# A change to a kernel

A Trainium2 kernel in raw Bass. Each change is traced through the code before it is run; then its result is given, and at the end why.

## The inputs

From the reference program:

~~~python
D_MODEL = 2048
BATCH = 1
SEQ = 512
DEPTH = 1
DEC_BATCH = 1
DEC_SEQ = 32
PAST_LEN = 128
CHUNK = 64
Q_BLOCK = 128
EPS = 1e-6
NEG_INF = -1e30
N_MOD = 6
MLA_HEADS = 8
QK_NOPE = 128
QK_ROPE = 64
V_HEAD = 128
KV_LORA = 512
ROPE_THETA = 10000.0
FOX_HEADS = 8
FOX_HEAD_DIM = 128
FORGET_BIAS_INIT = 2.0
PEER_HEADS = 8
N_KEYS = 128
N_EXPERTS = N_KEYS * N_KEYS
PEER_QDIM = 256
PEER_TOPK = 16
PEER_BLOCK = 128
MLA_Q_COLS = MLA_HEADS * (QK_NOPE + QK_ROPE)
FOX_COLS = FOX_HEADS * FOX_HEAD_DIM
SPLIT_0 = MLA_Q_COLS
SPLIT_1 = SPLIT_0 + KV_LORA
SPLIT_2 = SPLIT_1 + QK_ROPE
SPLIT_3 = SPLIT_2 + 3 * FOX_COLS
SPLIT_4 = SPLIT_3 + FOX_HEADS
SPLIT_5 = SPLIT_4 + D_MODEL
IN_COLS = SPLIT_5 + D_MODEL
kernel_name = "mla_fox_peer_streaming_encoder_step"
_drawn_inputs = setup_inputs
def setup_inputs(seed: int = 0) -> dict:
    key = jax.random.key(seed)
    ks = jax.random.split(key, 32)
    nrm = lambda k, shape, sc: jax.random.normal(k, shape, jnp.float32) * sc
    d = D_MODEL
    return {
        'x_prompt': nrm(ks[0], (BATCH, SEQ, d), 1.0),
        'x_sample': nrm(ks[1], (DEC_BATCH, DEC_SEQ, d), 1.0),
        'c_prompt': nrm(ks[2], (BATCH, d), 1.0),
        'c_sample': nrm(ks[3], (DEC_BATCH, d), 1.0),
        'cache_mla_latent': nrm(ks[4], (DEPTH, DEC_BATCH, PAST_LEN, KV_LORA), 1.0),
        'cache_mla_krope': nrm(ks[5], (DEPTH, DEC_BATCH, PAST_LEN, QK_ROPE), 1.0),
        'cache_fox_k': nrm(ks[6], (DEPTH, DEC_BATCH, PAST_LEN, FOX_HEADS, FOX_HEAD_DIM), 1.0),
        'cache_fox_v': nrm(ks[7], (DEPTH, DEC_BATCH, PAST_LEN, FOX_HEADS, FOX_HEAD_DIM), 1.0),
        'cache_fox_logf': jax.nn.log_sigmoid(nrm(ks[8], (DEPTH, DEC_BATCH, PAST_LEN, FOX_HEADS), 1.0) + FORGET_BIAS_INIT),
        'w_ada': nrm(ks[9], (DEPTH, d, N_MOD * d), 0.5 * d ** -0.5),
        'b_ada': nrm(ks[10], (DEPTH, N_MOD * d), 0.02),
        'norm1_g': 1.0 + nrm(ks[11], (DEPTH, d), 0.02),
        'w_in': nrm(ks[12], (DEPTH, d, IN_COLS), d ** -0.5),
        'fox_fbias': FORGET_BIAS_INIT + nrm(ks[13], (DEPTH, FOX_HEADS), 0.5),
        'kv_norm_g': 1.0 + nrm(ks[14], (DEPTH, KV_LORA), 0.02),
        'w_ukv': nrm(ks[15], (DEPTH, KV_LORA, MLA_HEADS * (QK_NOPE + V_HEAD)), KV_LORA ** -0.5),
        'w_o_mla': nrm(ks[16], (DEPTH, MLA_HEADS * V_HEAD, d), (MLA_HEADS * V_HEAD) ** -0.5),
        'w_o_fox': nrm(ks[17], (DEPTH, FOX_COLS, d), FOX_COLS ** -0.5),
        'w_out': nrm(ks[18], (DEPTH, d, d), d ** -0.5),
        'norm2_g': 1.0 + nrm(ks[19], (DEPTH, d), 0.02),
        'peer_wq': nrm(ks[20], (DEPTH, d, PEER_HEADS * PEER_QDIM), d ** -0.5),
        'peer_keys1': nrm(ks[21], (DEPTH, N_KEYS, PEER_QDIM // 2), (PEER_QDIM // 2) ** -0.5),
        'peer_keys2': nrm(ks[22], (DEPTH, N_KEYS, PEER_QDIM // 2), (PEER_QDIM // 2) ** -0.5),
        'peer_u': nrm(ks[23], (DEPTH, N_EXPERTS, d), d ** -0.5),
        'peer_v': nrm(ks[24], (DEPTH, N_EXPERTS, d), 1.0),
        'final_g': 1.0 + nrm(ks[25], (d,), 0.02),
    }
def setup_inputs(seed=0):
    import zlib
    import numpy as np
    out = dict(_drawn_inputs(seed))
    spreads = {}
    factors = {'cache_mla_krope': 2.912,
     'cache_fox_logf': 20.399,
     'norm1_g': 2.987,
     'kv_norm_g': 2.995,
     'final_g': 7.396,
     'norm2_g': 2.872}
    for name, (base, spread) in spreads.items():
        noise = np.random.default_rng([zlib.crc32(name.encode()), seed]).standard_normal(out[name].shape)
        drawn = base * np.exp(spread * noise) if base else spread * noise
        out[name] = __import__('jax').numpy.asarray(drawn.astype(out[name].dtype))
    for name, factor in factors.items():
        out[name] = (out[name] * factor).astype(out[name].dtype)
    return out
~~~

## The kernel

This version passes the check below. Parts that the changes do not touch are left out, as marked.

~~~python
import numpy as np
import concourse.bass as bass
from concourse import mybir
from contextlib import ExitStack
D, TP, TS, PAST = 2048, 512, 32, 128
T = TP + TS
P = 128
KC = D // P
NH, HD, ROPE, LORA = 8, 128, 64, 512
NKEY = T + PAST
QT = TP // P
NT = QT + 1
HALF = T // 2
# ... lines 14 to 19 left out
PH, NK, TOPK = 8, 128, 16
SLOTS = PH * TOPK
RING = 4
FB = 8
GR = 4
N_MOD = 6 * KC
ADA_A = 2 * KC
# ... lines 27 to 37 left out
DN = 3
TD = DN * P
NB = B_UT + NK * NK // P
S_AT = [(2, 0), (3, 0), (2, 128), (4, 0), (3, 256)]
S_W = [128 * (t + 1) for t in range(QT)] + [TS + PAST]
P_AT = [0, 128, 384, 768, 1280]
P_W = P_AT[-1] + S_W[-1]
# ... lines 45 to 47 left out
def rows(t):
    return P if t < QT else TS
# ... lines 50 to 57 left out
def build(nc, wstream, x_t, c_t, c_rows, b_ada, g1, g2, kvg, final_g, fbias, lat_cache, kr_cache, kf_cache, vf_cache,
          logf_cache, keys, peer_u, peer_v, aug_ones, consts, outs):
    F32, U32 = mybir.dt.float32, mybir.dt.uint32
    ACT, ALU, AX = mybir.ActivationFunctionType, mybir.AluOpType, mybir.AxisListType
# ... lines 62 to 66 left out
    with ExitStack() as ctx:
        def sb(name, shape, dt=F32):
            return ctx.enter_context(nc.sbuf_tensor(name, shape, dt))
        def sem(name):
            return ctx.enter_context(nc.semaphore(name))
        ring = sb("ring", [P, RING, D])
        hreg = sb("hreg", [P, KC, T])
        oreg = sb("oreg", [P, KC, T])
# ... lines 75 to 84 left out
        def area(name, w, p=P):
            return arena[0:p, offs[name]:offs[name] + w]
        v_tok = area("v", CW_A).rearrange("p (t c) -> p t c", t=6)
        lat_tok = arena[:, 0:NT * LORA].rearrange("p (t c) -> p t c", t=NT)
        latT = area("latT", 4 * NKEY).rearrange("p (k t) -> p k t", k=4)
# ... lines 90 to 98 left out
        prob = area("prob", P_W)
# ... lines 100 to 130 left out
        late = sb("late", [P, 2 * D])
        crow = late.rearrange("p (g n) -> p g n", g=2)
        fgb = late[:, 0:D]
        krT = sb("krT", [ROPE, NKEY])
# ... lines 135 to 137 left out
        kvgb = sb("kvgb", [P, LORA])
        keyT = sb("keyT", [P, 2, NK])
        cT = sb("cT", [P, KC, 2])
        bad = sb("bad", [P, N_MOD])
        g1T = sb("g1T", [P, KC])
        g2T = sb("g2T", [P, KC])
        mod = sb("mod", [P, N_MOD, 2])
        cf = sb("cf", [P, KC, 2])
        rstd = sb("rstd", [P, T])
        stat = sb("stat", [P, 4, NT])
# ... lines 148 to 153 stand in the diff
        idx8 = sb("idx8", [P, 4, GR], U32)
        got = sb("got", [P, 2, GR])
        stage = sb("stage", [P, 2, TD])
# ... lines 157 to 159 left out
        NS = TP * SLOTS // P + TS * SLOTS // P
        SL = NT * SLOTS
        experts = late[:, D:D + SL].bitcast(U32)
        at_dot = late[:, D + SL:D + 2 * SL].bitcast(U32)
        gates = late[:, D + 2 * SL:D + 3 * SL]
        gsum = sb("gsum", [P, NT * PH])
        wts = sb("wts", [P, NS])
        pb = [ctx.enter_context(nc.psum_tensor(f"pb{i}", [P, 512], F32)) for i in range(8)]
# ... lines 168 to 177 stand in the diff
        out_s = sem("out_s")
        sq_ok, ssq_ok, var_ok, rstd_ok = sem("sq_ok"), sem("ssq_ok"), sem("var_ok"), sem("rstd_ok")
        silu_ok = sem("silu_ok")
        ada_ok, row_ok, col_ps, col_ok = sem("ada_ok"), sem("row_ok"), sem("col_ps"), sem("col_ok")
        cf_ok, hn_ok, h_ok, h_half = sem("cf_ok"), sem("hn_ok"), sem("h_ok"), sem("h_half")
        tokm = sem("tokm")
        tokm_ev = sem("tokm_ev")
        lat_ss, lat_rs, lat_ok = sem("lat_ss"), sem("lat_rs"), sem("lat_ok")
# ... lines 186 to 192 stand in the diff
        rope_in, rope_ok = sem("rope_in"), sem("rope_ok")
        krt_ps, krt_ok = sem("krt_ps"), sem("krt_ok")
        s_ok, mx_ok, exp_ok, prob_ok = sem("s_ok"), sem("mx_ok"), sem("exp_ok"), sem("prob_ok")
# ... lines 196 to 200 left out
        q_ok, sc_ps, sc_ok = sem("q_ok"), sem("sc_ps"), sem("sc_ok")
# ... lines 202 to 213 left out
        ht_ps, ht_ok = sem("ht_ps"), sem("ht_ok")
# ... lines 215 to 218 left out
        block = ctx.enter_context(nc.Block())
        UB_MLA = 2
        UB_FOX = UB_MLA + 6 * NH
# ... lines 222 to 232 stand in the diff
            with sp.Fori(0, NB // RING) as i:
                for r in range(RING):
                    sp.wait_ge(w_used[r], i + 1)
                    sp.dma_start(ring[:, r, :], wstream[i * RING + r]).then_inc(w_in[r], 16)
            for b in range(NB // RING * RING, NB):
                sp.wait_ge(w_used[b % RING], b // RING + 1)
                sp.dma_start(ring[:, b % RING, :], wstream[b]).then_inc(w_in[b % RING], 16)
        @block.tensor
        def _(pe):
            def mm(out, lhsT, rhs, start=True, stop=True):
                return nc.tensor.matmul(out, lhsT, rhs, start=start, stop=stop)
            def tr(out, in_):
                p = in_.shape[0]
                return nc.tensor.transpose(out, in_, ident[0:p, 0:p])
            def blk(base, j, i=0, per=4):
                b = base + j
                pe.wait_ge(w_in[b % RING], 16 * (b // RING + 1) + 16 * (per // RING) * i)
                return b % RING
            def used(ins, slot):
                ins.then_inc(w_used[slot], 1)
            def ada_row(base, j, i, ps):
                s = blk(base, j, i)
                for k in range(KC):
                    last = mm(ps, cT[:, k, :], ring[:, s, k * P:(k + 1) * P], k == 0, k == KC - 1)
                last.then_inc(ada_ok, 1)
                pe.drain().then_inc(w_used[s], 1)
            def ada_cols(n, blocks, batch, ps):
                pe.wait_ge(row_ok, blocks)
                pe.wait_ge(col_ok, batch)
                for j in range(n):
                    last = mm(ps[:, 2 * j:2 * j + 2], mrow[:, j, :], ident[0:2, 0:2])
                last.then_inc(col_ps, 1)
            def sumsq():
# ... lines 266 to 276 stand in the diff
                    sumsq()
            def token_major(base, nblk, bank0, tiles, lhs, kper, first):
                for c in range(nblk):
                    s = blk(base, c)
                    for kk in range(kper):
# ... lines 282 to 284 left out
                        for t in tiles:
                            m = rows(t) if t < 5 else P
                            last = mm(pb[bank0 + t][0:m, :], lhs(k, t), ring[:, s, kk * 512:(kk + 1) * 512],
                                      k == 0, k == nblk * kper - 1)
                    used(last, s)
            def h_tile(k, t):
                return hreg[:, k, t * P:t * P + rows(t)]
# ... lines 292 to 308 stand in the diff
                for c in range(4):
                    last = tr(pb[t][:, c * P:c * P + m], lat_tok[0:m, t, c * P:(c + 1) * P])
                last.then_inc(latT_ps, 1)
            pe.wait_ge(logf_ok, 1)
            band = cn["band"]
            pe.wait_ge(rope_in, 2)
# ... lines 315 to 317 left out
            mm(pb[6][0:NH, PAST:PAST + TS], logf[0:TS, 4, :], band[0:TS, 0:TS], False, True).then_inc(cum_ps, 1)
            pe.wait_ge(latT_ok, NT)
            pe.wait_ge(cache_in, 16)
            pe.wait_ge(frow_ok, 1)
# ... lines 322 to 330 left out
            pe.wait_ge(f_z, 1)
            for t in range(NT):
                last = tr(pb[7][0:rows(t), t * ROPE:(t + 1) * ROPE], krT[:, t * P:t * P + rows(t)])
            last.then_inc(krt_ps, 1)
            pe.wait_ge(tokm_ev, 12)
            pe.wait_ge(krt_ok, 1)
            def project(s, lhs, m, src, width, unit0, i, per, ready=False):
                for hf in range(2):
                    u = unit0 + hf
                    pe.wait_ge(proj_free[hf], u // 2 + (per // 2) * i)
                    for k in range(src.shape[1]):
                        if ready and hf == 0:
                            pe.wait_ge(h_ok, KC + k + 1)
                        last = mm(pb[hf][0:m, 0:width], lhs(k), src[:, k, hf * width:(hf + 1) * width],
                                  k == 0, k == src.shape[1] - 1)
                    last.then_inc(proj, 1)
                return last
            def scores_mla(g):
# ... lines 349 to 351 left out
                for t in range(NT):
# ... lines 353 to 356 left out
                    last = mm(pb[b][0:m, c:c + S_W[t]], qr[:, q], krT[:, ks], False, True)
                last.then_inc(s_ok, 1)
            def scores_fox(g, h):
# ... lines 360 to 362 left out
                for t in range(NT):
                    m, (b, c) = rows(t), S_AT[t]
                    q = slice(t * P, t * P + m)
                    if t < QT:
                        mm(pb[b][0:m, c:c + S_W[t]], qn[:, q], kn[:, 0:S_W[t]], True, False)
                        last = mm(pb[b][0:m, c:c + S_W[t]], aug_q[:, q], aug_k[:, 0:S_W[t]], False, True)
                    else:
# ... lines 370 to 372 left out
                        last = mm(pb[b][0:m, c + TS:c + TS + PAST], aug_q[:, q], aug_k[:, T:NKEY], False, True)
                last.then_inc(s_ok, 1)
            def weighted_values(g):
                pe.wait_ge(prob_ok, g + 1)
                pe.wait_ge(o_ok, g + 1)
                def pt(bank, col, kt):
                    for t in range(kt, QT):
                        last = tr(pb[bank][:, col + (t - kt) * P:col + (t - kt + 1) * P],
# ... lines 381 to 398 left out
            def proj_mla(i):
                s = blk(B_MLA, 2, i)
                last = project(s, lambda k: ring[:, s, k * P:(k + 1) * P], P, hreg, HALF, UB_MLA, i, 6)
# ... lines 402 to 423 left out
            def proj_fox(i):
                s = blk(B_FOX, 2, i)
                project(s, lambda k: ring[:, s, k * P:(k + 1) * P], P, hreg, HALF, UB_FOX, i, 4)
                pe.drain().then_inc(w_used[s], 1)
                s2 = blk(B_FOX, 3, i)
                project(s2, lambda k: ring[:, s2, k * P:(k + 1) * P], P, hreg, HALF, UB_FOX + 2, i, 4)
                pe.drain().then_inc(w_used[s2], 1)
            def keys_out(h):
                pe.wait_ge(o_ok, NH + h + 1)
                for t in range(NT):
                    m = rows(t)
                    o = pb[5][0:m, t * P:(t + 1) * P] if t < QT else pb[6][0:m, 0:P]
                    last = tr(o, kn[:, t * P:t * P + m])
                last.then_inc(kt_ps, 1)
# ... lines 438 to 452 left out
            with pe.Fori(0, KC) as i:
                def unit(hf, q, s, off, src, k0, n):
                    for k in range(n):
                        last = mm(pb[4 * hf + q][:, 0:HALF], ring[:, s, off + k * P:off + (k + 1) * P],
# ... lines 457 to 462 left out
                pe.drain().then_inc(w_used[sf], 1)
                so = blk(B_MERGE, 2, i)
                for hf in range(2):
                    unit(hf, 2, so, 0, oreg, 0, NH)
                    unit(hf, 3, so, NH * P, oreg, NH, NH)
                pe.drain().then_inc(w_used[so], 1)
                sm = blk(B_MERGE, 3, i)
                for hf in range(2):
                    unit(hf, 0, sm, 0, hreg, 0, KC).then_inc(mg_ps, 1)
# ... lines 472 to 478 stand in the diff
                    project(s, lambda k: ring[:, s, k * P:(k + 1) * P], P, merged, HALF, UB_OUT + 2 * j, i, 4)
                    pe.drain().then_inc(w_used[s], 1)
            pe.wait_ge(sq_ok, 2)
# ... lines 482 to 484 left out
            pe.wait_ge(small_in, 16 * NSMALL)
            with pe.Fori(0, KC // 4) as i:
                for j in range(4):
                    s = blk(B_WQ, j, i)
                    project(s, lambda k: ring[:, s, k * P:(k + 1) * P], P, hreg, HALF, UB_WQ + 2 * j, i, 8, j == 0)
                    pe.drain().then_inc(w_used[s], 1)
                    pe.wait_ge(q_ok, 4 * i + j + 1)
                    pe.wait_ge(sc_ok, 4 * i + j + 1)
                    for t in range(NT):
                        m = rows(t)
                        o = pb[2][0:m, t * P:(t + 1) * P] if t < QT else pb[3][0:m, 0:P]
                        last = mm(o, qn_peer[:, t * P:t * P + m], keyT[:, j % 2, :])
                    last.then_inc(sc_ps, 1)
            def gate2_rows(g):
                for k in range(KC):
                    c = 4 + k // 4
                    last = mm(pb[c][:, (k % 4) * P:(k % 4 + 1) * P],
                              mod[:, 5 * KC + k, g:g + 1].to_broadcast([P, P]), ident)
                last.then_inc(g2_ps, 1)
            def tokens_of(src, t, m, s):
                for k in range(KC):
                    last = tr(pb[4 + k // 4][0:m, (k % 4) * P:(k % 4 + 1) * P], src[:, k, t * P:t * P + m])
                last.then_inc(s, 1)
            def dense(t0, t1):
                with pe.Fori(t0, t1) as i:
                    for j in range(4):
                        s = blk(B_UT, j, i)
                        pe.wait_ge(a_free[j], i + 1)
                        for k in range(KC):
                            last = mm(pb[j][:, 0:TD], ring[:, s, k * P:(k + 1) * P], hreg[:, k, 0:TD], k == 0, k == KC - 1)
# ... lines 515 to 527 stand in the diff
                pe.wait_ge(acc_free, n)
                if t == QT:
                    gate2_rows(1)
                    pe.wait_ge(g2_ok, 2)
                tokens_of(oreg, t, rows(t), x2t_ps)
            pe.wait_ge(acc_ok, 1)
            for c in range(4):
                last = mm(pb[c][0:TS, :], cn["stack"][:, 0:TS], accs[NT - 1][:, c * 512:(c + 1) * 512])
            last.then_inc(sum_ps, 1)
        @block.scalar
        def _(act):
            def a(out, in_, fn=ACT.Copy, **kw):
# ... lines 540 to 561 stand in the diff
                    for g, cols in enumerate((slice(0, TP), slice(TP, T))):
                        a(hreg[:, k, cols], hreg[:, k, cols], ACT.Identity, scale=cf[:, k, g:g + 1],
                          bias=mod[:, scale0 + k, g:g + 1]).then_inc(*((h_ok, 1) if g else (h_half, 1)))
            def copy_rows(n, blocks, batch, src):
                act.wait_ge(col_ps, batch)
# ... lines 567 to 577 stand in the diff
                a(lat_tok[0:m, t, :], pb[t][0:m, :], ACT.Square, accum_out=stat[0:m, 0, t:t + 1])
            act.drain().then_inc(lat_ss, 1)
            def rope_copy(bank, unit, kf, u):
                act.wait_ge(proj, u)
                act.wait_ge(rope_ok, kf)
                a(rope_x, pb[bank][0:ROPE, 0:HALF])
                a(rope_r[0:32, :], pb[bank][32:64, 0:HALF])
# ... lines 585 to 591 stand in the diff
            act.wait_ge(f_z, 1)
            a(fw[:, 2, :], fw[:, 1, :], ACT.Exp, scale=-1.0)
            act.drain()
            a(fw[:, 3, :], fw[:, 2, :], ACT.Ln, bias=1.0)
            act.drain().then_inc(f_l, 1)
            for t in range(NT):
                act.wait_ge(latT_ps, t + 1)
                m = rows(t)
                a(latT[:, :, t * P:t * P + m], pb[t][:, :].rearrange("p (c t) -> p c t", c=4)[:, :, 0:m]).then_inc(latT_ok, 1)
# ... lines 601 to 619 left out
            def copy_pt(g):
                act.wait_ge(pt_ps, 3 * g + 1)
                act.wait_ge(pv_ok, g + 1)
                act.wait_ge(aug_st, 64)
# ... lines 624 to 636 left out
            def evict_mla(i):
                act.wait_ge(s_ok, i)
                for hf in range(2):
                    act.wait_ge(proj, UB_MLA + hf + 1 + 6 * i)
                    a(qn[:, hf * HALF:(hf + 1) * HALF], pb[hf][:, 0:HALF]).then_inc(proj_free[hf], 1)
                for hf in range(2):
                    rope_copy(hf, 0, 2 + 2 * i + hf, UB_MLA + 2 + hf + 1 + 6 * i)
                    act.drain().then_inc(proj_free[hf], 1)
                    act.drain().then_inc(rope_in, 1)
# ... lines 646 to 663 left out
            def evict_fox(i):
                act.wait_ge(s_ok, NH + i)
                act.wait_ge(kt_ps, i)
                for hf in range(2):
                    act.wait_ge(proj, UB_FOX + hf + 1 + 4 * i)
                    a(qn[:, hf * HALF:(hf + 1) * HALF], pb[hf][:, 0:HALF], scale=SC_FOX).then_inc(proj_free[hf], 1)
                for hf in range(2):
                    act.wait_ge(proj, UB_FOX + 2 + hf + 1 + 4 * i)
                    a(kn[:, hf * HALF:(hf + 1) * HALF], pb[hf][:, 0:HALF]).then_inc(proj_free[hf], 1)
# ... lines 673 to 693 left out
            with act.Fori(0, KC) as i:
                for hf in range(2):
                    act.wait_ge(mg_ps, 2 * i + hf + 1)
                    act.wait_ge(mg_free[hf], i + 1)
                    a(sg[:, 2 * hf, :], pb[4 * hf][:, 0:HALF], ACT.Sigmoid)
# ... lines 699 to 705 stand in the diff
            with act.Fori(0, KC // 4) as i:
                for j in range(4):
                    n = 4 * i + j
                    for hf in range(2):
                        act.wait_ge(proj, UB_WQ + 2 * j + hf + 1 + 8 * i)
                        a(qn_peer[:, hf * HALF:(hf + 1) * HALF], pb[hf][:, 0:HALF]).then_inc(proj_free[hf], 1)
# ... lines 712 to 716 left out
                    act.drain().then_inc(sc_ok, 1)
            def dense_out(i, first=False):
                for j in range(4):
                    act.wait_ge(a_ps, 4 * i + j + 1)
                    if not first or j >= 2:
                        act.wait_ge(a_st[j % 2], 32 * i + 16 * (j // 2))
                    a(stage[:, j % 2, :], pb[j][:, 0:TD]).then_inc(a_free[j], 1)
                    act.wait_ge(a_free[j], i + 2)
                    act.dma_start(dots_dram[bass.ds(P * (4 * i + j), P), :], stage[:, j % 2, :]).then_inc(a_st[j % 2], 16)
            def to_sbuf(dst, banks, m):
                for c in range(4):
                    a(dst[0:m, c * 512:(c + 1) * 512], pb[banks + c][0:m, :])
# ... lines 729 to 745 stand in the diff
                dense_out(i)
            def gelu(n, c0, w):
                act.wait_ge(dot_ok, n + 1)
                a(wts[:, c0:c0 + w], wts[:, c0:c0 + w], ACT.Gelu).then_inc(gelu_ok, 1)
            gelu(0, (QT - 1) * SLOTS, SLOTS)
            gelu(1, QT * SLOTS, TS)
            with act.Fori(D1, NK // 4) as i:
                dense_out(i)
            def dots_in(c):
                with act.Fori(c * CH // FB, (c + 1) * CH // FB) as i:
                    for lap in range(2):
                        act.wait_ge(ss_in[lap], 16 * GR * (i + 1))
                        a(wts[:, bass.ds(FB * i + GR * lap, GR)], got[:, lap, :]).then_inc(ss_free[lap], 1)
                act.drain().then_inc(dot_ok, 1)
                gelu(2 + c, c * CH, CH)
            def finish(n, t):
# ... lines 762 to 766 left out
                a(stat[0:m, 1, t:t + 1], stat[0:m, 1, t:t + 1], ACT.Sqrt).then_inc(y_rs2, 1)
                act.wait_ge(y_ok, n + 1)
                dst = y_p[0, t * P:(t + 1) * P, :] if t < QT else y_s[0, :, :]
# ... lines 770 to 777 stand in the diff
                    act.wait_ge(y_ok, NT - 1)
                    to_sbuf(g2b, 4, P)
                    act.drain().then_inc(g2_ok, 1)
# ... lines 781 to 783 left out
        @block.vector
        def _(dve):
            v = nc.vector
            def mod_out(n, batch, idx, ps):
                dve.wait_ge(col_ps, batch + 2)
                v.tensor_tensor(mod[:, bass.ds(idx, n), :], ps.rearrange("p (n g) -> p n g", g=2),
                                bad[:, bass.ds(idx, n)].rearrange("p (n o) -> p n o", o=1).to_broadcast([P, n, 2]),
                                ALU.add).then_inc(col_ok, 1)
            def mod_blocks(base, js, i, idx):
                for q, j in enumerate(js):
                    b = base + j
                    sl = b % RING
                    dve.wait_ge(w_in[sl], 16 * (b // RING + 1) + 16 * i)
# ... lines 797 to 801 left out
                    v.tensor_tensor_reduce(out=ring[:, sl, :], in0=ring[:, sl, :], in1=crow[:, 1, :], scale=1.0, scalar=0.0,
                                           op0=ALU.mult, op1=ALU.add, accum_out=msum[:, q, 1:2]).then_inc(w_used[sl], 1)
                dve.drain()
                n = len(js)
                v.reduce_sum(msum[:, 0:n, 0:1].rearrange("p n o -> p (n o)"), part[:, 0:n, :], AX.X)
                dve.drain()
# ... lines 808 to 845 stand in the diff
            v.reciprocal(stat[:, 1, :], stat[:, 1, :])
            dve.drain().then_inc(lat_rs, 1)
            def rotate(dst, hf, n):
                dve.wait_ge(rope_in, n)
                cols = slice(hf * HALF, (hf + 1) * HALF)
                v.tensor_tensor(rope_x, rope_x, cn["cos"][0:ROPE, cols], ALU.mult)
                v.tensor_tensor(rope_r, rope_r, cn["sin"][0:ROPE, cols], ALU.mult)
# ... lines 853 to 857 left out
            dve.wait_ge(f_ps, 1)
# ... lines 859 to 866 left out
            dve.drain().then_inc(f_z, 1)
            dve.wait_ge(lat_rs, 2)
            for t in range(NT):
                m = rows(t)
                v.scalar_tensor_tensor(lat_tok[0:m, t, :], pb[t][0:m, :], stat[0:m, 1, t:t + 1], kvgb[0:m, :],
                                       ALU.mult, ALU.mult).then_inc(lat_ok, 1)
            dve.wait_ge(f_l, 1)
# ... lines 874 to 878 left out
            dve.drain().then_inc(logf_ok, 1)
            dve.wait_ge(cum_ps, 1)
# ... lines 881 to 884 left out
            dve.drain().then_inc(frow_ok, 1)
# ... lines 886 to 924 left out
            with dve.Fori(0, KC) as i:
                mod_blocks(B_MERGE, (1,), i, 4 * KC + i)
                for hf in range(2):
                    dve.wait_ge(sig_ok, 2 * i + hf + 1)
                    s0, s1 = sg[:, 2 * hf, :], sg[:, 2 * hf + 1, :]
                    v.tensor_tensor(s0, s0, pb[4 * hf + 2][:, 0:HALF], ALU.mult)
                    v.tensor_tensor(s1, s1, pb[4 * hf + 3][:, 0:HALF], ALU.mult)
# ... lines 932 to 940 stand in the diff
                        dve.wait_ge(proj, UB_OUT + 2 * j + hf + 1 + 4 * i)
                        parts = [(0, HALF, 0)] if hf == 0 else [(HALF, TP, 0), (TP, T, 1)]
                        for a_, b_, g in parts:
                            xr = oreg[:, bass.ds(2 * i + j, 1), a_:b_].rearrange("p o t -> p (o t)")
                            v.scalar_tensor_tensor(xr, pb[hf][:, a_ - hf * HALF:b_ - hf * HALF],
                                                   mod[:, bass.ds(2 * KC + 2 * i + j, 1), g:g + 1].rearrange("p o g -> p (o g)"),
                                                   xr, ALU.mult, ALU.add)
                        dve.drain().then_inc(proj_free[hf], 1)
                    xr = oreg[:, bass.ds(2 * i + j, 1), :].rearrange("p o t -> p (o t)")
# ... lines 950 to 958 stand in the diff
            def top16(src, rest, val, ind):
                n = len(src)
                for q in range(n):
                    v.max(val[q][:, 0:8], src[q])
                dve.drain()
                for q in range(n):
                    v.max_index(ind[q][:, 0:8], val[q][:, 0:8], src[q])
# ... lines 966 to 975 left out
            with dve.Fori(0, PH // 2) as i:
                for b in range(2):
                    h = 2 * i + b
                    dve.wait_ge(sc_ok, 4 * i + 2 * b + 3)
# ... lines 980 to 1029 left out
            def dot_products(n, t, q0, trips, off):
                dve.wait_ge(ht_ok, n + 1)
                with dve.Fori(q0, q0 + trips) as i:
                    for e in range(FB):
                        r, lap = e % GR, e // GR
                        dve.wait_ge(g_in[r], 32 * i + 16 * (lap + 1))
                        v.tensor_tensor_reduce(out=vring[:, r, :], in0=vring[:, r, :], in1=h2_tok[n], scale=1.0, scalar=0.0,
                                               op0=ALU.mult, op1=ALU.add, accum_out=dots[:, e:e + 1]).then_inc(g_used[r], 1)
# ... lines 1038 to 1050 left out
            def values(n, q0, trips, off):
                acc = accs[n]
                with dve.Fori(q0, q0 + trips) as i:
                    for e in range(FB):
                        r, lap = e % GR, e // GR
                        dve.wait_ge(g_in[r], 32 * i + 16 * (lap + 1))
                        v.scalar_tensor_tensor(acc, vring[:, r, :], wts[:, bass.ds(FB * (i + off) + e, 1)], acc, ALU.mult, ALU.add)
                        dve.drain().then_inc(g_used[r], 1)
            def finish(n, t):
# ... lines 1060 to 1085 left out
                v.scalar_tensor_tensor(y[0:m, :], y[0:m, :], st, fgb[0:m, :], ALU.mult, ALU.mult).then_inc(y_ok, 1)
            late = (QT - 1) * TRIP
# ... lines 1088 to 1092 left out
            values(0, q, h, late - q)
            weights(1, QT * SLOTS, TS)
            clear(NT - 1)
            values(NT - 1, q + h, TRIP_S, late + TRIP - q - h)
            values(0, q + h + TRIP_S, AHEAD, late - q - TRIP_S)
            finish(0, QT - 1)
# ... lines 1099 to 1109 stand in the diff
        def _(pool):
            g = nc.gpsimd
            pool.sem_inc(rt_used, 2)
            for s in w_used + mg_free + g_used + a_free + ss_free + [sc_ok, col_ps, col_ok, o_ok, pv_ok]:
# ... lines 1114 to 1117 left out
            pool.wait_ge(logf_ok, 1)
            pool.dma_start(lf_p[0, 0].rearrange("(t p) h -> p t h", p=P), logf[:, 0:QT, :]).then_inc(out_s, 16)
            pool.dma_start(lf_s[0, 0], logf[0:TS, QT, :]).then_inc(out_s, 16)
            pool.wait_ge(frow_ok, 1)
            pool.dma_start(aug_q_dram[:, 0, :], frow[:, 0, 0:T]).then_inc(aug_st, 16)
            pool.dma_start(aug_k_dram[:, 1, :], frow[:, 1, :]).then_inc(aug_st, 16)
            pool.dma_start(aug_q_dram[:, 1, :], aug_ones[:, 0:T]).then_inc(aug_st, 16)
            pool.dma_start(aug_k_dram[:, 0, :], aug_ones).then_inc(aug_st, 16)
            pool.wait_ge(krt_ok, 1)
            pool.dma_start(kr_p[0, 0].rearrange("(t p) d -> p t d", p=P), ktok[:, 0:QT, 0:ROPE]).then_inc(out_s, 16)
            pool.dma_start(kr_s[0, 0], ktok[0:TS, QT, 0:ROPE]).then_inc(out_s, 16)
# ... lines 1129 to 1145 left out
            pool.wait_ge(aug_st, 64)
            kfp_o = kf_p[0, 0].rearrange("(t p) h d -> p t h d", p=P)
            with pool.Fori(0, NH) as i:
                pool.wait_ge(s_ok, NH + i)
                pool.sem_inc(pool_on, 1)
                pool.dma_start(aug_q, aug_q_dram[bass.ds(i, 1)].rearrange("o r t -> (o r) t")).then_inc(aug_in, 16)
                pool.dma_start(aug_k, aug_k_dram[bass.ds(i, 1)].rearrange("o r t -> (o r) t")).then_inc(aug_in, 16)
# ... lines 1153 to 1155 left out
                pool.dma_start(kfp_o[:, :, bass.ds(i, 1), :].rearrange("p t o d -> p t (o d)"), ktok[:, 0:QT, :]).then_inc(kt_out, 16)
                pool.dma_start(kf_s[0, 0, :, bass.ds(i, 1), :].rearrange("s o d -> s (o d)"), ktok[0:TS, QT, :]).then_inc(kt_out, 16)
            pool.wait_ge(route_ok, 1)
            def index(src, c, place, s, n, free=None):
# ... lines 1160 to 1163 left out
                g.tensor_copy(idx, src[:, bass.ds(c, GR)]).then_inc(s, 1)
# ... lines 1165 to 1167 left out
            def gather_row(table, idx, r, n):
                pool.wait_ge(g_used[r], n)
                pool.sem_inc(pool_on, 1)
                g.indirect_dma_start(out=vring[:, r, :], out_offset=None, in_=table,
                                     in_offset=bass.IndirectOffsetOnAxis(ap=idx[:, r:r + 1], axis=0)).then_inc(g_in[r], 16)
            def gather_dot(idx, lap, r):
                g.indirect_dma_start(out=got[:, lap, r:r + 1], out_offset=None, in_=dots_dram.rearrange("e (t o) -> (e t) o", o=1),
                                     in_offset=bass.IndirectOffsetOnAxis(ap=idx[:, r:r + 1], axis=0)).then_inc(ss_in[lap], 16)
            def gathers(table, q, off, dots=()):
                for lap in range(2):
                    rows_ = index(experts, FB * (q + off) + GR * lap, lap, idx_ok[0], 2 * q + lap + 1)
                    share = [(i, l2) for i in dots for l2 in range(2)]
                    share = share[len(dots) * lap:len(dots) * (lap + 1)]
                    at = [(index(at_dot, FB * i + GR * l2, 2 + l2, idx_ok[1], 2 * i + l2 + 1, (ss_free[l2], i + 1)), l2)
                          for i, l2 in share]
                    for r in range(GR):
                        gather_row(table, rows_, r, 2 * q + lap + 1)
                        for idx, l2 in at:
                            gather_dot(idx, l2, r)
            late = (QT - 1) * TRIP
            with pool.Fori(0, TRIP + TRIP_S) as q:
                gathers(peer_u, q, late)
            q0 = TRIP + TRIP_S
            with pool.Fori(q0, q0 + TRIP - AHEAD) as q:
                gathers(peer_v, q, late - q0)
            q1 = q0 + TRIP - AHEAD
            with pool.Fori(q1, q1 + TRIP_S) as q:
                gathers(peer_v, q, late + TRIP - q1)
            for j in range(2):
# ... lines 1197 to 1208 stand in the diff
            pool.wait_ge(kt_out, 32 * NH)
            pool.wait_ge(lat_out, 32)
def kernel(**inp):
    import concourse.bacc as bacc
    from concourse.bass_utils import run_bass_kernel_spmd
    x = {k: np.ascontiguousarray(v) for k, v in inp.items()}
# ... lines 1215 to 1218 left out
    def block(w):
        return w.reshape(-1, P, w.shape[1]).transpose(1, 0, 2).reshape(P, -1)
    def pad(*parts):
        b = np.zeros((P, D), np.float32)
        at = 0
        for p_ in parts:
            b[:, at:at + p_.shape[1]] = p_
            at += p_.shape[1]
        return b
    w_in, w_ada, ukv = x["w_in"][0], x["w_ada"][0], x["w_ukv"][0]
    q_w = HD + ROPE
    o_lat = NH * q_w
    o_kr = o_lat + LORA
    o_fox = o_kr + ROPE
    o_f = o_fox + 3 * NH * HD
    o_gm = o_f + NH
# ... lines 1235 to 1239 left out
    stream = np.empty((NB, P, D), np.float32)
    n = [0]
    def put(b):
        stream[n[0]] = b
        n[0] += 1
    for j in range(ADA_A):
# ... lines 1246 to 1252 stand in the diff
    for h in range(NH):
        put(ada_t(2 * KC + 2 * h))
        put(ada_t(2 * KC + 2 * h + 1))
        put(block(w_in[:, h * q_w:h * q_w + HD]))
        put(pad(block(w_in[:, h * q_w + HD:(h + 1) * q_w]), block(ukv_h[:, h, 0])))
# ... lines 1258 to 1332 left out
~~~

## The check

Each version is built for the chip and then run in the instruction-level simulator with its race detector on. The run must end, and the outputs must be finite and agree with the reference within bounds. A version can fail by a data race, a semaphore race, a deadlock, NaN or inf, wrong values, a read of memory that it has not written, or a refusal by the build. The simulator fills memory that was never written with NaN and refuses most reads of bytes that still belong to an earlier tile.

## Change 1, to the kernel above

~~~diff
--- before.py
+++ after.py
@@ -148,6 +148,7 @@
         fb = sb("fb", [P, NH])
         fw = sb("fw", [P, 6, NT * NH])
         logf = sb("logf", [P, 6, NH])
+        fT = area("prob", T, NH)
         frow = area("probT", 2 * NKEY, NH).rearrange("p (r t) -> p r t", r=2)
         mrow = sb("mrow", [2, 4, P])
         dots = sb("dots", [P, FB])
@@ -168,10 +169,10 @@
         w_in = [sem(f"w_in{r}") for r in range(RING)]
         w_used = [sem(f"w_used{r}") for r in range(RING)]
         small_in = sem("small_in")
-        c_in, cst_in = sem("c_in"), sem("cst_in")
+        c_in, cst_in, bada_in = sem("c_in"), sem("cst_in"), sem("bada_in")
         crow_in, crow_ok, fg_in = sem("crow_in"), sem("crow_ok"), sem("fg_in")
-        x_in = sem("x_in")
-        x_in2 = sem("x_in2")
+        x_in = [sem(f"x_in{k}") for k in range(4)]
+        x_in2 = [sem(f"x_in2_{j}") for j in range(2)]
         cache_in = sem("cache_in")
         kfp_in = sem("kfp_in")
         vfp_in = sem("vfp_in")
@@ -186,7 +187,7 @@
         latT_ps, latT_ok = sem("latT_ps"), sem("latT_ok")
         lat_out = sem("lat_out")
         v_out = sem("v_out")
-        f_ps, f_z, f_l, logf_ok, cum_ps, frow_ok, aug_st = (sem("f_ps"), sem("f_z"), sem("f_l"), sem("logf_ok"),
+        f_in, f_ps, f_z, f_l, logf_ok, cum_ps, frow_ok, aug_st = (sem("f_in"), sem("f_ps"), sem("f_z"), sem("f_l"), sem("logf_ok"),
                                                             sem("cum_ps"), sem("frow_ok"), sem("aug_st"))
         proj = sem("proj")
         proj_free = [sem(f"proj_free{b}") for b in range(2)]
@@ -222,11 +223,13 @@
         UB_OUT = UB_FOX + 4 * NH
         UB_WQ = UB_OUT + 2 * KC
         AD_A = KC // 2
-        NSMALL = 8
+        NSMALL = 7
+        A_PARTS = ((0, ADA_A // 4 - 2), (ADA_A // 4 - 2, ADA_A // 4))
         ORDER = [QT - 1] + list(range(DN)) + [QT]
         D0, D1 = 2, 17
         AHEAD = SLOTS // FB // 4
-        CH = SLOTS // 2
+        CH = FB * AHEAD
+        NCH = SLOTS // CH
         TRIP, TRIP_S = SLOTS // FB, TS * SLOTS // P // FB
         @block.sync
         def _(sp):
@@ -266,11 +269,11 @@
                 for hf in range(2):
                     mm(pb[hf][:, 0:HALF], cn["ones"], rstd[:, hf * HALF:(hf + 1) * HALF]).then_inc(ssq_ok, 1)
             pe.wait_ge(silu_ok, 1)
-            pe.wait_ge(cst_in, 16)
-            for t0 in (0, ADA_A // 8):
-                with pe.Fori(t0, t0 + ADA_A // 8) as i:
+            for t0, t1 in A_PARTS:
+                with pe.Fori(t0, t1) as i:
                     for j in range(4):
                         ada_row(0, j, i, pb[2 + j][0:2, 0:P])
+                    pe.wait_ge(cst_in, 16)
                     ada_cols(4, 4 * i + 4, i + 1, pb[6])
                 if t0 == 0:
                     pe.wait_ge(sq_ok, 1)
@@ -292,17 +295,17 @@
             token_major(B_CKV, CKV, 0, range(NT), h_tile, 4, 0)
             pe.drain().then_inc(tokm, 1)
             s = blk(B_KRF, 0)
+            kf_w = ROPE + NH
             for hf in range(2):
                 for k in range(KC):
-                    last = mm(pb[5 + hf][0:ROPE, 0:HALF], ring[:, s, k * ROPE:(k + 1) * ROPE],
+                    last = mm(pb[5 + hf][0:kf_w, 0:HALF], ring[:, s, k * kf_w:(k + 1) * kf_w],
                               hreg[:, k, hf * HALF:(hf + 1) * HALF], k == 0, k == KC - 1)
                 last.then_inc(proj, 1)
+            pe.drain().then_inc(w_used[s], 1)
+            pe.wait_ge(f_in, 1)
             for t in range(NT):
-                for k in range(KC):
-                    last = mm(pb[7][0:rows(t), t * NH:(t + 1) * NH], h_tile(k, t),
-                              ring[:, s, KC * ROPE + k * NH:KC * ROPE + (k + 1) * NH], k == 0, k == KC - 1)
+                last = tr(pb[7][0:rows(t), t * NH:(t + 1) * NH], fT[:, t * P:t * P + rows(t)])
             last.then_inc(f_ps, 1)
-            pe.drain().then_inc(w_used[s], 1)
             for t in range(NT):
                 pe.wait_ge(lat_ok, t + 1)
                 m = rows(t)
@@ -472,7 +475,6 @@
                 pe.drain().then_inc(w_used[sm], 1)
             for b in range(2):
                 pe.wait_ge(mg_free[b], KC + 1)
-            pe.wait_ge(x_in2, 16)
             with pe.Fori(0, KC // 2) as i:
                 for j in range(2):
                     s = blk(B_OUT, 2 + j, i)
@@ -515,13 +517,17 @@
                         last.then_inc(a_ps, 1)
                         pe.drain().then_inc(w_used[s], 1)
             gate2_rows(0)
+            pe.wait_ge(sc_ok, KC + 1)
+            dense(0, 1)
             pe.wait_ge(g2_ok, 1)
-            for n, t in enumerate((QT - 1, QT)):
-                tokens_of(hreg, t, rows(t), ht_ps)
-                pe.wait_ge(ht_ok, n + 1)
+            tokens_of(hreg, QT - 1, P, ht_ps)
+            dense(1, D0)
+            pe.wait_ge(ht_ok, 1)
+            tokens_of(hreg, QT, TS, ht_ps)
+            dense(D0, D0 + 1)
+            pe.wait_ge(ht_ok, 2)
             tokens_of(oreg, QT - 1, P, x2t_ps)
-            pe.wait_ge(sc_ok, KC + 1)
-            dense(0, NK // 4)
+            dense(D0 + 1, NK // 4)
             for n, t in enumerate(ORDER):
                 if n == 0:
                     continue
@@ -540,22 +546,13 @@
                 return nc.scalar.activation(out, in_, fn, **kw)
             act.dma_start(cT[:, :, :], c_t).then_inc(c_in, 16)
             act.dma_start(cst[:, :], consts).then_inc(cst_in, 16)
-            act.dma_start(oreg[:, :, :], x_t).then_inc(x_in, 16)
-            act.dma_start(bad[:, :], b_ada).then_inc(small_in, 16)
-            act.dma_start(g1T[:, :], g1).then_inc(small_in, 16)
-            act.dma_start(g2T[:, :], g2).then_inc(small_in, 16)
-            act.dma_start(kvgb[:, :], kvg.to_broadcast([P, LORA])).then_inc(small_in, 16)
-            act.dma_start(fb[:, :], fbias.to_broadcast([P, NH])).then_inc(small_in, 16)
-            act.dma_start(keyT[:, :, :], keys).then_inc(small_in, 16)
-            act.dma_start(late[:, :], c_rows.to_broadcast([P, 2 * D])).then_inc(crow_in, 16)
-            act.dma_start(logf[:, 5, :], logf_cache).then_inc(small_in, 16)
-            act.dma_start(krT[:, T:NKEY], kr_cache).then_inc(small_in, 16)
-            act.dma_start(latT[:, :, T:NKEY], lat_cache).then_inc(cache_in, 16)
+            act.dma_start(bad[:, :], b_ada).then_inc(bada_in, 16)
             act.wait_ge(c_in, 16)
             a(cT[:, :, :], cT[:, :, :], ACT.Silu).then_inc(silu_ok, 1)
-            def norm(n, scale0):
+            def root(n):
                 act.wait_ge(var_ok, n + 1)
                 a(rstd[:, :], rstd[:, :], ACT.Sqrt).then_inc(rstd_ok, 1)
+            def norm(n, scale0):
                 with act.Fori(0, KC) as k:
                     act.wait_ge(hn_ok, n * KC + k + 1)
                     act.wait_ge(cf_ok, n + 1)
@@ -567,11 +564,25 @@
                 for j in range(n):
                     act.wait_ge(ada_ok, blocks - n + j + 1 if len(src) > 1 else blocks)
                     a(mrow[:, j, :], src[j] if len(src) > 1 else src[0][:, j * P:(j + 1) * P]).then_inc(row_ok, 1)
-            with act.Fori(0, ADA_A // 4) as i:
+            def rows_trip(i):
                 copy_rows(4, 4 * i + 4, i + 1, [pb[2 + j][0:2, 0:P] for j in range(4)])
+            for i in range(4):
+                rows_trip(i)
+                act.dma_start(oreg[:, 4 * i:4 * i + 4, :], x_t[:, 4 * i:4 * i + 4, :]).then_inc(x_in[i], 16)
+            for dst, src in ((g1T[:, :], g1), (g2T[:, :], g2), (kvgb[:, :], kvg.to_broadcast([P, LORA])),
+                             (fb[:, :], fbias.to_broadcast([P, NH])), (keyT[:, :, :], keys), (logf[:, 5, :], logf_cache),
+                             (krT[:, T:NKEY], kr_cache)):
+                act.dma_start(dst, src).then_inc(small_in, 16)
+            rows_trip(4)
+            act.dma_start(latT[:, :, T:NKEY], lat_cache).then_inc(cache_in, 16)
+            act.dma_start(late[:, :], c_rows.to_broadcast([P, 2 * D])).then_inc(crow_in, 16)
+            rows_trip(5)
+            root(0)
+            with act.Fori(*A_PARTS[1]) as i:
+                rows_trip(i)
+            norm(0, 0)
             act.wait_ge(crow_in, 16)
             a(late[:, :], late[:, :], ACT.Silu).then_inc(crow_ok, 1)
-            norm(0, 0)
             act.wait_ge(tokm, 1)
             for t in range(NT):
                 m = rows(t)
@@ -585,7 +596,10 @@
                 a(rope_r[32:64, :], pb[bank][0:32, 0:HALF])
                 return act.drain()
             for hf in range(2):
-                rope_copy(5 + hf, hf, hf, hf + 1).then_inc(rope_in, 1)
+                rope_copy(5 + hf, hf, hf, hf + 1)
+                a(fT[:, hf * HALF:(hf + 1) * HALF], pb[5 + hf][ROPE:ROPE + NH, 0:HALF])
+                act.drain().then_inc(rope_in, 1)
+            act.drain().then_inc(f_in, 1)
             act.wait_ge(lat_rs, 1)
             a(stat[:, 1, :], stat[:, 1, :], ACT.Sqrt)
             act.drain().then_inc(lat_rs, 1)
@@ -699,7 +713,9 @@
                     a(sg[:, 2 * hf + 1, :], pb[4 * hf + 1][:, 0:HALF], ACT.Sigmoid)
                     act.drain().then_inc(sig_ok, 1)
             act.wait_ge(mg_ps, 2 * KC)
-            act.dma_start(oreg[:, :, :], x_t).then_inc(x_in2, 16)
+            act.dma_start(oreg[:, 0:4, :], x_t[:, 0:4, :]).then_inc(x_in2[0], 16)
+            act.dma_start(oreg[:, 4:KC, :], x_t[:, 4:KC, :]).then_inc(x_in2[1], 16)
+            root(1)
             norm(1, 3 * KC)
             act.dma_start(fgb, final_g.to_broadcast([P, D])).then_inc(fg_in, 16)
             act.wait_ge(s_clear, 1)
@@ -729,17 +745,17 @@
             act.wait_ge(g2_ps, 1)
             to_sbuf(g2b, 4, P)
             act.drain().then_inc(g2_ok, 1)
+            dense_out(0, True)
             act.wait_ge(ht_ps, 1)
             to_sbuf(h2_tok[0], 4, P)
             act.drain().then_inc(ht_ok, 1)
+            with act.Fori(1, D0) as i:
+                dense_out(i)
             act.wait_ge(ht_ps, 2)
             for g in range(4):
                 for c in range(4):
                     a(h2_tok[1][32 * g:32 * g + TS, c * 512:(c + 1) * 512], pb[4 + c][0:TS, :])
             act.drain().then_inc(ht_ok, 1)
-            dense_out(0, True)
-            with act.Fori(1, D0) as i:
-                dense_out(i)
             act.wait_ge(smx_in, 1)
             a(gates[:, :], gates[:, :], ACT.Exp).then_inc(smx_ok, 1)
             with act.Fori(D0, D1) as i:
@@ -770,8 +786,8 @@
                 act.dma_start(dst, accs[n][0:m, :]).then_inc(y_out[n % 2], 16)
             dots_in(0)
             for n, t in enumerate(ORDER):
-                for c in (2 * t + 1, 2 * t + 2):
-                    if 1 <= n <= DN and c < 2 * DN:
+                for c in range(NCH * t + 1, NCH * (t + 1) + 1):
+                    if 1 <= n <= DN and c < NCH * DN:
                         dots_in(c)
                 if t == QT:
                     act.wait_ge(g2_ps, 2)
@@ -808,38 +824,49 @@
                 v.tensor_tensor(mod[:, bass.ds(idx, n), :], msum[:, 0:n, :],
                                 bad[:, bass.ds(idx, n)].rearrange("p (n o) -> p n o", o=1).to_broadcast([P, n, 2]), ALU.add)
                 dve.drain()
-            def norm(n, src, g, scale0):
+            def norm(n):
                 for hf in range(2):
                     dve.wait_ge(ssq_ok, 2 * n + hf + 1)
                     v.tensor_scalar(rstd[:, hf * HALF:(hf + 1) * HALF], pb[hf][:, 0:HALF], 1.0 / D, EPS, ALU.mult, ALU.add)
                 dve.drain()
                 v.reciprocal(rstd[:, :], rstd[:, :])
                 dve.drain().then_inc(var_ok, 1)
-            def norm2(n, src, g, scale0):
+            def scaled(n):
                 dve.wait_ge(rstd_ok, n + 1)
+                with dve.Fori(0, KC) as k:
+                    v.tensor_tensor(hreg[:, bass.ds(k, 1), :].rearrange("p o t -> p (o t)"),
+                                    oreg[:, bass.ds(k, 1), :].rearrange("p o t -> p (o t)"), rstd[:, :], ALU.mult).then_inc(hn_ok, 1)
+            def coefs(g, scale0):
                 v.tensor_scalar(cf[:, :, :], mod[:, scale0:scale0 + KC, :], 1.0, None, ALU.add)
                 dve.drain()
                 v.tensor_tensor(cf[:, :, :], cf[:, :, :], g[:, :].rearrange("p (k o) -> p k o", o=1).to_broadcast([P, KC, 2]), ALU.mult)
                 dve.drain().then_inc(cf_ok, 1)
-                with dve.Fori(0, KC) as k:
-                    v.tensor_tensor(hreg[:, bass.ds(k, 1), :].rearrange("p o t -> p (o t)"),
-                                    src[:, bass.ds(k, 1), :].rearrange("p o t -> p (o t)"), rstd[:, :], ALU.mult).then_inc(hn_ok, 1)
             v.memset(stat[:, :, :], 1.0)
             v.memset(logf[:, 0:5, :], 0.0)
             v.memset(fw[:, :, :], 0.0)
-            dve.wait_ge(x_in, 16)
+            def squares(k):
+                dve.wait_ge(x_in[k], 16)
+                v.tensor_tensor(hreg[:, 4 * k:4 * k + 4, :], oreg[:, 4 * k:4 * k + 4, :], oreg[:, 4 * k:4 * k + 4, :], ALU.mult)
+            for t0, t1 in A_PARTS:
+                if t0 == 0:
+                    for i in range(t1):
+                        if i == 0:
+                            dve.wait_ge(bada_in, 16)
+                        if 1 <= i <= 4:
+                            squares(i - 1)
+                        if i == 5:
+                            dve.drain()
+                            v.reduce_sum(rstd[:, :], hreg[:, :, :].rearrange("p k t -> p t k"), AX.X)
+                            dve.drain().then_inc(sq_ok, 1)
+                        mod_out(4, i, 4 * i, pb[6][:, 0:8])
+                    norm(0)
+                    scaled(0)
+                else:
+                    with dve.Fori(t0, t1) as i:
+                        mod_out(4, i, 4 * i, pb[6][:, 0:8])
+            dve.drain()
             dve.wait_ge(small_in, 16 * NSMALL)
-            v.tensor_tensor(hreg[:, :, :], oreg[:, :, :], oreg[:, :, :], ALU.mult)
-            dve.drain()
-            v.reduce_sum(rstd[:, :], hreg[:, :, :].rearrange("p k t -> p t k"), AX.X)
-            dve.drain().then_inc(sq_ok, 1)
-            for t0 in (0, ADA_A // 8):
-                with dve.Fori(t0, t0 + ADA_A // 8) as i:
-                    mod_out(4, i, 4 * i, pb[6][:, 0:8])
-                if t0 == 0:
-                    norm(0, oreg, g1T, KC)
-            dve.drain()
-            norm2(0, oreg, g1T, KC)
+            coefs(g1T, KC)
             dve.wait_ge(lat_ss, 1)
             v.tensor_scalar(stat[:, 1, :], stat[:, 0, :], 1.0 / LORA, EPS, ALU.mult, ALU.add)
             dve.drain()
@@ -932,9 +959,8 @@
                     dve.drain()
                     v.tensor_tensor(merged[:, bass.ds(i, 1), hf * HALF:(hf + 1) * HALF].rearrange("p o t -> p (o t)"), s0, s1, ALU.add)
                     dve.drain().then_inc(mg_free[hf], 1)
-            dve.wait_ge(x_in2, 16)
             v.memset(rstd[:, :], 0.0)
-            with dve.Fori(0, KC // 2) as i:
+            def add_out(i):
                 mod_blocks(B_OUT, (0, 1), i, 5 * KC + 2 * i)
                 for j in range(2):
                     for hf in range(2):
@@ -950,9 +976,16 @@
                     v.tensor_tensor(hreg[:, 0, :], xr, xr, ALU.mult)
                     dve.drain()
                     v.tensor_tensor(rstd[:, :], rstd[:, :], hreg[:, 0, :], ALU.add)
+            dve.wait_ge(x_in2[0], 16)
+            with dve.Fori(0, 2) as i:
+                add_out(i)
+            dve.wait_ge(x_in2[1], 16)
+            with dve.Fori(2, KC // 2) as i:
+                add_out(i)
             dve.drain().then_inc(sq_ok, 1)
-            norm(1, oreg, g2T, 4 * KC)
-            norm2(1, oreg, g2T, 4 * KC)
+            norm(1)
+            coefs(g2T, 4 * KC)
+            scaled(1)
             dve.wait_ge(proj_free[1], UB_WQ // 2)
             v.memset(s_head[:, :, QT, :, :], 0.0)
             dve.drain().then_inc(s_clear, 1)
@@ -1099,11 +1132,10 @@
             q += TRIP + TRIP_S
             for n in range(1, 1 + DN):
                 clear(n)
-                for hf in range(2):
-                    c = 2 * (n - 1) + hf
+                for c in range(NCH * (n - 1), NCH * n):
                     weights(2 + c, c * CH, CH)
-                    values(n, q, TRIP // 2, c * TRIP // 2 - q)
-                    q += TRIP // 2
+                    values(n, q, AHEAD, c * AHEAD - q)
+                    q += AHEAD
                 finish(n, n - 1)
             finish(NT - 1, QT)
         @block.gpsimd
@@ -1197,12 +1229,11 @@
                 pool.wait_ge(a_st[j], 16 * NK // 2)
             q1 += TRIP_S
             with pool.Fori(0, AHEAD) as i:
-                gathers(peer_v, i + q1, late - q0 - TRIP_S, [2 * i, 2 * i + 1])
+                gathers(peer_v, i + q1, late - q0 - TRIP_S, [i])
             q0 += TRIP + TRIP_S
-            half = TRIP // 2
-            with pool.Fori(0, DN * TRIP - half) as i:
-                gathers(peer_v, i + q0, -q0, [i + half])
-            with pool.Fori(DN * TRIP - half, DN * TRIP) as i:
+            with pool.Fori(0, DN * TRIP - AHEAD) as i:
+                gathers(peer_v, i + q0, -q0, [i + AHEAD])
+            with pool.Fori(DN * TRIP - AHEAD, DN * TRIP) as i:
                 gathers(peer_v, i + q0, -q0)
             pool.wait_ge(out_s, 64)
             pool.wait_ge(v_out, 32)
@@ -1246,7 +1277,7 @@
         put(ada(j))
     for c in range(CKV):
         put(block(w_in[c * 512:(c + 1) * 512, o_lat:o_kr]))
-    put(pad(block(w_in[:, o_kr:o_fox]), block(w_in[:, o_f:o_gm])))
+    put(pad(block(np.concatenate([w_in[:, o_kr:o_fox], w_in[:, o_f:o_gm]], axis=1))))
     ukv_h = ukv.reshape(LORA, NH, 2, HD)
     for c in range(MLAV):
         put(block(ukv_h[:, 4 * c:4 * c + 4, 1].reshape(LORA, 512)))
~~~

### Trace

1. Hunks in order.
- `fT` is a view of the `prob` area, 8 partitions by 544. New semaphores are `bada_in`, `x_in[0..3]`, `x_in2[0..1]` and `f_in`.
- `NSMALL` 8→7; `A_PARTS` = (0,6),(6,8); `CH` = 8·4 = 32; `NCH` = 4.
- PE: ada split at 6, with `cst_in` waited inside the loop. The forget logits come out as partitions 64..71 of pb[5]/pb[6] and are transposed into pb[7]. The `x_in2` wait goes. Dense trips interleave with token transposes.
- ACT: input DMAs spread among ada trips, `norm` split into `root` and `norm`, `fT` copies, `x_in2` halved, dense_out reordered, `dots_in` in quarters.
- DVE: `squares` inside the ada trips; `norm`, `scaled`, `coefs` separated; `add_out` in two loops; `values` in quarters.
- Pool: dot gathers follow the new chunk size. Host: the B_KRF block holds 72 columns per k.

2. Do the ada trips deadlock? `col_ps` and `col_ok` start at 1. Trip 0: ACT waits `col_ps`≥1 and copies four rows; PE waits `row_ok`≥4 and `col_ok`≥1, then makes `col_ps` 2; DVE waits 0+2 and makes `col_ok` 2. DVE trip 1 first runs `squares(0)`, waiting on `x_in[0]`, which ACT issues after `rows_trip(0)`. DVE trip 4 waits `x_in[3]`, issued after `rows_trip(3)`; that needs `col_ps`≥4, so PE trips 0..2, whose last needs `col_ok`≥3, given by `mod_out` 0 and 1. Trip 5 needs no new x. No cycle.

3. The split at 6: DVE increments `sq_ok` before `mod_out(5)`, and PE waits for it after trip 5. `sumsq` uses pb[0], pb[1]; `norm(0)` makes `var_ok` 1; ACT reaches `root(0)` after `rows_trip(5)`. `scaled(0)` needs only `rstd_ok`. PE trip 6 needs `col_ok`≥7 = 1+6, already there; trip 7 needs 8, from `mod_out` 6 after `scaled`. ACT does trips 6 and 7 and then `norm(0, 0)`, while `coefs` follows DVE trip 7 and a drain. `mod` columns 16..31 are therefore written before `cf`. This closes.

4. Who writes bytes before the moved reads? `bad`: `bada_in` is waited before the first `mod_out`. `ident`: `cst_in` is waited before `ada_cols`, and `ada_row` needs only `cT` and `ring`. The `small_in` list has g1T, g2T, kvgb, fb, keyT, logf, krT: seven, matching 16·7. DVE waits for all of them before `coefs` reads `g1T`. Each x quarter has its own semaphore, so no wait can be met by a mixture of quarters, the hazard the Trainium skill's DMA page describes for transfers sharing one.

5. Squares: quarter k writes hreg[4k:4k+4]. Trip 5 drains before `reduce_sum` reads all 16, and drains again before `sq_ok`. `scaled` then overwrites hreg only after that. ACT `norm(0,0)` reads slice k at `hn_ok`≥k+1. The Silu of `late` now follows `norm(0,0)`; no printed DVE wait before `cf_ok` needs `crow_ok`, so it cannot stall the norm.

6. The forget path. Host block: reshape(16,128,72) gives column k·72+c, 1152 columns, and PE slices `k * kf_w`. Output is 72 partitions by 272 fp32, within a bank. ACT reads `pb[5 + hf][ROPE:ROPE + NH, ...]`, starting at 64, and writes fT from 0, both quadrant starts; it wrote `rope_r` across quadrants already. `tr(pb[7][0:m, 8t:8t+8], fT[:, ...])` uses ident[0:8,0:8], legal shapes. For t=4 it covers 512..543, 32 rows, the same cells as before.

7. Handshake there: ACT's hf=1 copy waits `rope_ok`≥1, from DVE's rotate at `rope_in`≥1; DVE reaches the rotates before `dve.wait_ge(f_ps, 1)`. `f_in` follows a drain after both fT copies, and PE then transposes. Does PE overwrite pb[6] too soon? The `cum` matmuls wait `rope_in`≥2, and each `rope_in` increment now follows the fT copy. Closed.

8. Does fT overlap a live area? `offs` is left out. `lat_tok` covers arena columns 0..2559; if `prob` lies there, ACT wrote its squares earlier and drained, and DVE writes `lat_tok` only after `f_z`, hence after `f_ps`, hence after PE read fT. `latT` receives the cache by DMA, but it must coexist with `prob` through the MLA heads. The printed lines show no conflict; the layout itself stays unseen.

9. Second x load: issued at `mg_ps`≥32. PE's `project` reads `merged`, not oreg, so the removed PE wait guarded nothing PE reads there. DVE `add_out` 0,1 touches oreg 0..3 after `x_in2[0]`; trips 2..7 touch 4..15 after `x_in2[1]`. DVE's write of hreg[:,0,:] follows `sig_ok`=32, given after ACT saw `mg_ps`=32, when the matmuls reading hreg are complete. `coefs(g2T)` moves ahead of `rstd_ok`; the old readers of `cf` finished in the first norm. `scaled(1)` still waits `rstd_ok`≥2.

10. Dense start. PE waits `sc_ok`≥17 before writing pb[0..3], so ACT has read pb[0..3]. Orders:
- PE: dense 0, `g2_ok`, tokens, dense 1, `ht_ok` 1, tokens, dense 2, `ht_ok` 2, x2 tokens, dense 3..31.
- ACT: `g2_ok`, out 0, `ht_ok` 1, out 1, `ht_ok` 2, `smx_in`, out 2...

Dense 1 waits `a_free`≥2, from out 0. Out 1 waits `a_st`≥32 = two stores per stage slot; with j≥2, 48. Dense 2 waits `a_free`≥3, from out 1, before PE needs `ht_ok` 2; ACT gives that without dense 2. Dense uses banks 0..3 and tokens 4..7, so copies and matmuls do not meet. Closed.

11. Dot chunks. Pool's AHEAD section gathers dots 0..3; the next loop has i=0..43 giving 4..47. Each [i] shares (i,0) to lap 0 and (i,1) to lap 1, so `idx_ok[1]` rises 2i+l2+1 in order. ACT `dots_in(c)` covers 4c..4c+3: c=0 first, then 1..4, 5..8, 9..11, twelve in all. `gelu(2+c)` waits `dot_ok`≥3+c = 2+(c+1).

12. Is there a cycle through lookahead? Chunk 1 needs dots 4..7, gathered in value trips 0..3. Pool trip 3 lap 1 needs rows freed by DVE's trip 3 lap 0, inside `values` of chunk 0, so dots 7 are issued before DVE waits for chunk 1. Dot 5 needs `ss_free`≥6, from ACT's dot 4, after ACT `finish(0)`; DVE has done its `finish(0)` side without Pool. At the boundary, `dots_in(4)` needs dots 16..19 from trips 12..15, all before DVE `finish(1)`. The last chunk, dots 44..47, comes from trips 40..43, before values 44. No cycle.

13. DVE offsets: `c * AHEAD - q` plus i gives 4c..4c+3; q rises 4 each, 48 in total, matching Pool. `weights` is left out, but width 32 is already used by `weights(1, QT * SLOTS, TS)`.

14. Weighing: no fault follows from the printed lines. The riskiest new access is fT in the `prob` area, ordered by `f_in` before PE's read and by `f_ps`→`f_z` before `lat_tok` is rewritten; the unseen `offs` is the residual risk. The forecast is that the version passes.

Verdict before the run: it passes the check (chance of passing: 84 in 100).

### Result

The version passed the check.

## Why change 1 passed

A near version failed with a semaphore race:

~~~text
SemaphoreRace: Activation (I-2231) increments semaphore 114:x_in from 16 to 32 and is not ordered after DVE (I-3491)'s wait for it >= 16, which can be met by Activation (I-2221) (incremented it to 16) and also by this update: on hardware the wait may pass after either.
~~~

From that version to this one:

~~~diff
--- before.py
+++ after.py
@@ -170,7 +170,7 @@
         w_used = [sem(f"w_used{r}") for r in range(RING)]
         small_in = sem("small_in")
-        c_in, cst_in = sem("c_in"), sem("cst_in")
+        c_in, cst_in, bada_in = sem("c_in"), sem("cst_in"), sem("bada_in")
         crow_in, crow_ok, fg_in = sem("crow_in"), sem("crow_ok"), sem("fg_in")
-        x_in = sem("x_in")
+        x_in = [sem(f"x_in{k}") for k in range(4)]
         x_in2 = [sem(f"x_in2_{j}") for j in range(2)]
         cache_in = sem("cache_in")
@@ -224,5 +224,5 @@
         UB_WQ = UB_OUT + 2 * KC
         AD_A = KC // 2
-        NSMALL = 8
+        NSMALL = 7
         A_PARTS = ((0, ADA_A // 4 - 2), (ADA_A // 4 - 2, ADA_A // 4))
         ORDER = [QT - 1] + list(range(DN)) + [QT]
@@ -547,5 +547,5 @@
             act.dma_start(cT[:, :, :], c_t).then_inc(c_in, 16)
             act.dma_start(cst[:, :], consts).then_inc(cst_in, 16)
-            act.dma_start(bad[:, :], b_ada).then_inc(small_in, 16)
+            act.dma_start(bad[:, :], b_ada).then_inc(bada_in, 16)
             act.wait_ge(c_in, 16)
             a(cT[:, :, :], cT[:, :, :], ACT.Silu).then_inc(silu_ok, 1)
@@ -569,5 +569,5 @@
             for i in range(4):
                 rows_trip(i)
-                act.dma_start(oreg[:, 4 * i:4 * i + 4, :], x_t[:, 4 * i:4 * i + 4, :]).then_inc(x_in, 16)
+                act.dma_start(oreg[:, 4 * i:4 * i + 4, :], x_t[:, 4 * i:4 * i + 4, :]).then_inc(x_in[i], 16)
             for dst, src in ((g1T[:, :], g1), (g2T[:, :], g2), (kvgb[:, :], kvg.to_broadcast([P, LORA])),
                              (fb[:, :], fbias.to_broadcast([P, NH])), (keyT[:, :, :], keys), (logf[:, 5, :], logf_cache),
@@ -846,5 +846,5 @@
             v.memset(fw[:, :, :], 0.0)
             def squares(k):
-                dve.wait_ge(x_in, 16 * (k + 1))
+                dve.wait_ge(x_in[k], 16)
                 v.tensor_tensor(hreg[:, 4 * k:4 * k + 4, :], oreg[:, 4 * k:4 * k + 4, :], oreg[:, 4 * k:4 * k + 4, :], ALU.mult)
             for t0, t1 in A_PARTS:
@@ -852,5 +852,5 @@
                     for i in range(t1):
                         if i == 0:
-                            dve.wait_ge(small_in, 16)
+                            dve.wait_ge(bada_in, 16)
                         if 1 <= i <= 4:
                             squares(i - 1)
~~~

The delicate place is the quartered load of `oreg` while DVE is already squaring earlier quarters. ACT issues quarter 1 after `rows_trip(1)`. That waits for `col_ps`≥2, which PE's trip 0 supplies with `col_ok`≥1, already preset, and for `ada_ok` up to 8, from the `ada_row` calls of PE's trip 1, which wait for nothing from DVE. DVE's first `squares` comes in its trip 1, so nothing makes ACT's second DMA follow DVE's wait for the first, or the completion of the first.

In the near version every quarter incremented one `x_in` and DVE waited `16 * (k + 1)`. The message shows the pair: I-2221 brings it to 16, I-2231 takes it from 16 to 32, and I-3491's wait for ≥16 may be met by either. The Trainium skill's DMA page gives the chip's reason: up to 16 SDMA engines each post +1, so two transfers in flight can together fill a count before the first has landed. Here `x_in[i]` on the DMA and `dve.wait_ge(x_in[k], 16)` give each quarter its own count.

The `bada_in` split travels along, but the message does not name `small_in`. The next `small_in` DMAs follow `rows_trip(3)`, which needs `col_ps`≥4, hence `col_ok`≥3 from DVE's trips 0 and 1. DVE's `small_in` wait in trip 0 precedes them, so the code already ordered that one.

The trace in hindsight. The forecast was right. Step 4 decided it: one semaphore per x quarter, tied to the hazard of mixed increments. Steps 2 and 3 recount correctly: `rows_trip(3)` needs `col_ps`≥4, and PE trip 6 needs `col_ok`≥7. Steps 11 to 13 also recount: dots 0..3 then 4..47, twelve chunks, 48 value trips. Step 8 rested on the left-out `offs`, and step 13 on the left-out `weights`; the pass settles both doubts for the checker only. Step 4 did not show that quarter 1's DMA can be issued before DVE's first `x_in` wait and before quarter 0 has landed, which is what makes the separate semaphores necessary.

To carry over. When one load is split into several DMAs, check for each partial wait whether the next DMA on the same semaphore is ordered after that wait or after the increments that the wait counts; if it is ordered after neither, give each part its own semaphore.
